# A change to a kernel

A Trainium2 kernel in raw Bass. Each change is traced through the code before it is run; then its result is given, and at the end why.

## The inputs

From the reference program:

~~~python
D_MODEL = 1024
BATCH = 1
SEQ = 512
DEPTH = 2
CHUNK = 64
EPS = 1e-6
HEAD_DIM = 64
H_A = D_MODEL // (2 * HEAD_DIM)
A_PREV_CHUNKS = 8
MAX_REL_DIST = 256
H_B = D_MODEL // (2 * HEAD_DIM)
H_B_KV = H_B // 4
B_WINDOW = 128
B_PREV_CHUNKS = B_WINDOW // CHUNK
ATTN_PROJ = 3 * H_A * HEAD_DIM + H_B * HEAD_DIM + 2 * H_B_KV * HEAD_DIM
D_INNER = 2 * D_MODEL
SSM_HEAD_DIM = 64
SSM_HEADS = D_INNER // SSM_HEAD_DIM
SSM_GROUPS = 4
SSM_STATE = 128
SSM_CONV = 4
SSD_CHUNK = 64
SSM_CONV_CH = D_INNER + 2 * SSM_GROUPS * SSM_STATE
SSM_PROJ = D_INNER + SSM_CONV_CH + SSM_HEADS
D_FF = ((8 * D_MODEL // 3 + 127) // 128) * 128
FFN_CONV = 3
N_A_LAYERS = DEPTH // 2
N_B_LAYERS = DEPTH - N_A_LAYERS
CONV_WIDTH = 31
DIFF_HEADS = 8
DIFF_HEAD_DIM = 64
DIFF_V_DIM = 2 * DIFF_HEAD_DIM
ROT_DIM = DIFF_HEAD_DIM // 4
ROPE_THETA = 500000.0
Q_BLOCK = 128
MEM_TOKENS = 256
MEM_HEADS = 4
MEM_HEAD_DIM = D_MODEL // MEM_HEADS
FFN_HIDDEN = -(-(8 * D_MODEL) // (3 * 256)) * 256
def setup_inputs(seed=0):
    out = dict(first_inputs(seed))
    for name, value in second_inputs(seed + 1).items():
        if name != "x":
            out[name + "_2"] = value
    return out
def setup_inputs(seed=0):
    import zlib
    import numpy as np
    out = dict(_drawn_inputs(seed))
    spreads = {}
    factors = {'q_norm_a': 7.153,
     'k_norm_a': 7.672,
     'q_norm_b': 5.0,
     'k_norm_b': 4.255,
     'ffn_conv_b': 3.245,
     'norm_mix_2': 5.823,
     'norm_mem_2': 8.0,
     'norm_ffn_2': 4.509,
     'norm_final_2': 25.63,
     'conv_b_pw1_2': 8.0,
     'conv_b_dw_2': 4.812,
     'conv_ln_g_2': 4.957,
     'conv_ln_b_2': 8.0,
     'conv_b_pw2_2': 5.491,
     'kv_norm_2': 6.828,
     'diff_lambda_q1_2': 3.634,
     'diff_lambda_k1_2': 7.067,
     'diff_lambda_k2_2': 7.846,
     'diff_subln_g_2': 170.124,
     'sinks': 64.0}
    for name, (base, spread) in spreads.items():
        noise = np.random.default_rng([zlib.crc32(name.encode()), seed]).standard_normal(out[name].shape)
        drawn = base * np.exp(spread * noise) if base else spread * noise
        out[name] = __import__('jax').numpy.asarray(drawn.astype(out[name].dtype))
    for name, factor in factors.items():
        out[name] = (out[name] * factor).astype(out[name].dtype)
    return out
~~~

## The kernel

This version passes the check below. Parts that the changes do not touch are left out, as marked.

~~~python
import math
from contextlib import ExitStack
import numpy as np
import concourse.bass as bass
from concourse import mybir
F32 = mybir.dt.float32
F32R = mybir.dt.float32r
BF16 = mybir.dt.bfloat16
I32 = mybir.dt.int32
ALU = mybir.AluOpType
ACT = mybir.ActivationFunctionType
AX_X = mybir.AxisListType.X
ds = bass.ds
P = 128
S = 512
D = 1024
KD = D // P
# ... lines 18 to 25 left out
M = 256
# ... lines 27 to 31 left out
BANKS = 4
# ... lines 33 to 35 left out
RING = 4
PROBS = 4
# ... lines 38 to 60 left out
NCST = sum(n for _, n in CONSTS)
# ... lines 62 to 69 left out
        self.slab0, self.chunk0 = slab0, chunk0
# ... lines 71 to 78 left out
        st = Stream(name, chunks, kc, slab, chunk)
# ... lines 80 to 104 left out
ALL = ("attn", "ffn0", "ssm", "ffn1", "conf", "mem0", "glu0", "diff", "mem1", "glu1", "final")
OF = {"attn": ("attn_in", "attn_out0", "attn_out1"), "ffn0": ("ffn_in0", "ffn_out0"), "ssm": ("ssm_in", "ssm_out"),
      "ffn1": ("ffn_in1", "ffn_out1"), "conf": ("pw1", "mem_k0", "mem_v0", "pw2"), "mem0": ("mem_q0", "mem_out0"),
      "glu0": ("glu_in0", "glu_out0"), "diff": ("diff_in", "mem_kv1", "diff_out"),
      "mem1": ("mem_q1", "mem_out1"), "glu1": ("glu_in1", "glu_out1"), "final": ()}
GAIN = {"attn": "norm_mix0", "ffn0": "norm_ffn0", "ssm": "norm_mix1", "ffn1": "norm_ffn1", "conf": "norm_mix2_0",
        "mem0": "norm_mem2_0", "glu0": "norm_ffn2_0", "diff": "kv_norm", "mem1": "norm_mem2_1",
        "glu1": "norm_ffn2_1", "final": "norm_final"}
def build(nc, A, out, stages=ALL):
# ... lines 114 to 116 left out
    with ExitStack() as ctx:
        sems = {}
        def sem(name):
            if name not in sems:
                sems[name] = ctx.enter_context(nc.semaphore(name))
            return sems[name]
        base = (nc.sbuf_base + 63) // 64 * 64
        cursor = [base]
        def sb(name, shape, dt=F32):
            t = nc.alloc_sbuf_tensor_at(name, list(shape), dt, offset=cursor[0])
            n = int(np.prod(shape[1:])) * (2 if dt == BF16 else 4)
            cursor[0] += (n + 31) // 32 * 32
            assert cursor[0] <= nc.sbuf_usable_end, (name, cursor[0] - nc.sbuf_usable_end)
            return t
# ... lines 131 to 147 left out
        acc = sb("acc", [P, S])
# ... lines 149 to 178 left out
        rel_t = sb("rel_t", [P, 8, 640])
# ... lines 180 to 182 left out
        cst = sb("cst", [P, NCST])
# ... lines 184 to 186 left out
        m_v = sb("m_v", [P, M // P, D])
        behind_m = cursor[0]
        cursor[0] = a_common
        d_q = sb("d_q", [P, KD, S])
        cursor[0] = behind_m
        d_k = sb("d_k", [P, RING, S])
# ... lines 193 to 199 stand in the diff
        lam_e = sb("lam_e", [P, 4])
        o_r = sb("o_r", [P, NT * KD])
        o_diag = a_pt_t
# ... lines 203 to 244 left out
        bank = [ctx.enter_context(nc.psum_tensor(f"bank{i}", [P, 512], F32)) for i in range(8)]
# ... lines 246 to 250 left out
        w_landed = [sem(f"w_landed{i}") for i in range(SLOTS)]
        w_split = sem("w_split")
        w_half = sem("w_half")
        w_used = sem("w_used")
        bank_free = sem("bank_free")
        const_first, const_in = sem("const_first"), sem("const_in")
        x_in = [sem(f"x_in{c}") for c in range(KD)]
        init_done = sem("init_done")
        x_sq, x_hi, x_lo, x_acc = (sem(n) for n in ("x_sq", "x_hi", "x_lo", "x_acc"))
        acc_zero = sem("acc_zero")
        nrm_sum, nrm_root, nrm_ready = (sem(n) for n in ("nrm_sum", "nrm_root", "nrm_ready"))
        dve_step = sem("dve_step")
        f_tap, f_conv, f_silu, f_prod, f_hi, f_lo = (sem(n) for n in ("f_tap", "f_conv", "f_silu", "f_prod", "f_hi", "f_lo"))
        out_ready, out_done = sem("out_ready"), sem("out_done")
        q_sq, q_sum, q_root, q_rec, q_bc, q_ready = (
            sem(n) for n in ("q_sq", "q_sum", "q_root", "q_rec", "q_bc", "q_ready"))
        b_score, b_max, b_exp, b_sink, b_turn, b_copied, b_pv, b_rec, b_otok, b_ot, b_oh, b_ol = (
            sem(n) for n in ("b_score", "b_max", "b_exp", "b_sink", "b_turn", "b_copied", "b_pv", "b_rec", "b_otok", "b_ot",
                             "b_oh", "b_ol"))
        v_turned, v_ready = sem("v_turned"), sem("v_ready")
        a_score, a_max, a_exp, a_prob, a_turn, a_pt, a_pv, a_oh, a_ol = (
            sem(n) for n in ("a_score", "a_max", "a_exp", "a_prob", "a_turn", "a_pt", "a_pv", "a_oh", "a_ol"))
        cst_in, cst_ready, sink_in, sink_ready, rel_done = (
            sem(n) for n in ("cst_in", "cst_ready", "sink_in", "sink_ready", "rel_done"))
        rel_in = [sem(f"rel_in{h}") for h in range(8)]
# ... lines 276 to 328 left out
        def released(k):
# ... lines 330 to 334 left out
            if kind == "values":
                return v_ready, 2 + VALUES.index(n) + 1
# ... lines 337 to 351 left out
        def mem_units():
            units, groups = [], []
            for h in range(KD // 2):
                first = len(units)
                for t in range(NT):
                    scores = [(m_q[:, 2 * h + k, t * P:(t + 1) * P], m_k[:, 2 * h + k, :], 0, M) for k in range(2)]
                    u = Unit(scores, M, 0.0625)
                    u.pv = [(m_v[:, kt, (2 * h + d) * P:(2 * h + d + 1) * P], kt, 2 * h + d, 0, P, t)
# ... lines 360 to 364 left out
        def diff_units():
            units, groups = [], []
            for h in range(KD):
                first = len(units)
                for t in range(NT):
                    nk = P * (t + 1)
                    for comp in range(2):
                        lo, hi = 64 * comp, 64 * comp + 64
                        u = Unit([(d_q[lo:hi, h, t * P:(t + 1) * P], d_k[lo:hi, h % RING, 0:nk], 0, nk),
                                  (ident_b[:], masks_b[:, 1, :], nk - P, P)], nk, 0.125)
                        u.pv = [(d_v[:, h % RING, kt * P:(kt + 1) * P], kt, h, 0, P, t) for kt in range(t + 1)]
# ... lines 376 to 378 left out
        UNITS["diff"] = diff_units()
# ... lines 380 to 404 left out
        def share_of(k):
            return s_ea0[:, k, :] if k < 2 else s_ea[:, k % 4, :]
        def conv_bank(p):
            return bank[4 + p % 3]
        m_landed, m_half, m_split = sem("m_landed"), sem("m_half"), sem("m_split")
        r_rot, r_t, r_c, r_done = sem("r_rot"), sem("r_t"), sem("r_c"), sem("r_done")
# ... lines 411 to 416 stand in the diff
            sem(n) for n in ("c_gate", "c_sig", "c_dia", "c_pe", "c_step", "c_done", "c_out"))
        c_msum, c_mrow, c_cent, c_csq, c_vsum, c_rec, c_norm, c_silu = (
            sem(n) for n in ("c_msum", "c_mrow", "c_cent", "c_csq", "c_vsum", "c_rec", "c_norm", "c_silu"))
        s_padded, s_tap, s_conv, s_v, s_e, s_e0, s_tp, s_tokd, s_eld = (
            sem(n) for n in ("s_padded", "s_tap", "s_conv", "s_v", "s_e", "s_e0", "s_tp", "s_tokd", "s_eld"))
        s_made, s_taken, s_state, s_xw_d, s_xd_d, s_scaled = (sem(n) for n in ("s_made", "s_taken", "s_state", "s_xw_d", "s_xd_d", "s_scaled"))
        s_bc, s_exp, s_mask, s_dec, s_cp, s_m, s_y, s_yb, s_yz, s_sq, s_sum, s_root, s_rec, s_dia, s_spread, s_yn = (
            sem(n) for n in ("s_bc", "s_exp", "s_mask", "s_dec", "s_cp", "s_m", "s_y", "s_yb", "s_yz", "s_sq", "s_sum",
                             "s_root", "s_rec", "s_dia", "s_spread", "s_yn"))
        s_part = sem("s_part")
        s_yh, s_yl, s_zd, s_split, s_low = (sem(n) for n in ("s_yh", "s_yl", "s_zd", "s_split", "s_low"))
        block = ctx.enter_context(nc.Block())
        @block.sync
        def _(sp):
            def load_stream(st):
                w = A["w_" + st.name]
                def turn(i, chunks):
                    for j in range(chunks):
                        for t in range(st.per):
# ... lines 436 to 439 left out
                            src = w[ds(4 * i + j, 1), :, ks] if not isinstance(i, int) \
                                else w[4 * i + j:4 * i + j + 1, :, ks]
                            sp.dma_start(w_raw[:, slot, 0:st.width], src.rearrange("a p n -> (a p) n")) \
# ... lines 443 to 451 left out
        def _(pool):
# ... lines 453 to 457 left out
            pool.affine_select(out=ident[:], in_=ident[:], compare_op=ALU.not_equal, fill=1.0, base=0,
# ... lines 459 to 464 left out
            def attn_stream(st):
                for c in range(st.chunks):
                    if 3 <= c < 11:
                        pool.dma_start(rel_t[:, c - 3, :], A["rel_t"][c - 3]).then_inc(rel_in[c - 3], 16)
                    if 6 <= c < 14:
# ... lines 470 to 473 left out
                        pool.tensor_scalar(rel_t[:, h, :], rel_t[:, h, :], 8.0, None, ALU.mult).then_inc(rel_done, 1)
                        pool.wait_ge(rel_done, 2 * h + 1)
                        pool.tensor_tensor(rel_t[:, h, S:], rel_t[:, h, S:], masks_b[:, 0, :], ALU.add).then_inc(rel_done, 1)
# ... lines 477 to 539 left out
            def ssm_scan():
                for n in range(KI):
# ... lines 542 to 548 left out
                    for g, r in items:
                        if r == 3:
                            ssm_inputs(g)
                        elif r == 5:
                            ssm_values(g)
                        elif r == 7:
# ... lines 555 to 562 left out
        def _(pe):
# ... lines 564 to 566 left out
            def gemm(st, hi, lo, n, ready, after=None, peel=0, tail=0, start=0, stop=None, after_i=None):
                def chunk(c, j, i):
                    b = bank[(st.chunk0 + j) % BANKS][:, 0:n]
# ... lines 570 to 594 left out
            def v_turn(src, v, new, n, bnk):
                pe.wait_ge(bank_free, new)
                pe.wait_ge(v_ready, v + 1)
# ... lines 598 to 600 left out
            def attention(units, groups, peers=1, out=None):
# ... lines 602 to 621 left out
                def turn(m):
                    u = units[peers * (m + 1) - 1]
                    src = a_prob_t[:, peers * m % PROBS, :]
# ... lines 625 to 662 left out
            def attn():
                st, first, wo = ST["attn_in"], ST["attn_out0"], ST["attn_out1"]
                x0 = KD * nrm[0]
                def projections():
                    for c in range(18):
# ... lines 668 to 670 left out
                        pe.wait_ge(bank_free, BANKS + place - 1)
# ... lines 672 to 682 left out
                    for c in range(KD):
# ... lines 684 to 686 left out
                        pe.wait_ge(bank_free, BANKS + place - 1)
# ... lines 688 to 699 left out
                def feed(n):
                    for _ in range(n):
                        next(work, None)
# ... lines 703 to 707 left out
                def spread(c):
                    g, i = place_of(c)
                    pe.wait_ge(q_rec, 2 * g + 2)
                    pe.matmul(bank[7][:], heads[:, i * P:(i + 1) * P], acc[0:32, :], start=True, stop=True).then_inc(q_bc, 1)
                def values(c):
                    pe.wait_ge(bank_free, BANKS + st.chunk0 + c + 1)
# ... lines 714 to 727 left out
                def score(m):
# ... lines 729 to 734 left out
                    for half in range(2):
                        lo, hi = 64 * half, 64 * half + 64
                        q = b_q[lo:hi, pair - 4 if is_rel(m) else 4 + pair, t * P:(t + 1) * P]
                        k = b_k[lo:hi, pair - 4 if is_rel(m) else 4, k0:k0 + nk]
# ... lines 739 to 749 left out
                def outputs(m):
                    pair, t = m // NT, m % NT
                    k0, nk = keys_of(m)
                    if t == 0:
                        pe.wait_ge(v_ready, 2 + 1 + max(pair - 3, 0))
# ... lines 755 to 757 left out
                    for half in range(2):
# ... lines 759 to 761 left out
                        for kt in range(nk // P):
                            v0 = k0 + kt * P + 64 * half
                            mm = pe.matmul(bank[6][:, o:o + 64], b_pt[:, u % 4, kt * P:(kt + 1) * P], b_v[:, vs, v0:v0 + 64],
                                           start=(kt == 0), stop=(kt == nk // P - 1), skip_group_check=True)
                    mm.then_inc(b_pv, 1)
                for x in range(SLOT0):
                    feed(EARLY[x])
# ... lines 769 to 772 left out
                for m in range(BM + 2):
                    if m < BM:
                        score(m)
                    for f in range(3):
                        x = SLOT0 + 3 * m + f
                        feed(attn_fed(x) - attn_fed(x - 1))
# ... lines 779 to 787 left out
            def mem(l):
                gemm(ST[f"mem_q{l}"], xh, xl, S, x_ready(KD * nrm[0]), first_sum, peel=4)
                keep_clock(6)
                pe.wait_ge(bank_free, BANKS + ST[f"mem_q{l}"].chunk0 + KD)
                pe.wait_ge(v_ready, 2 + vt[0])
# ... lines 793 to 795 left out
            def diff():
                st, kv, wo = ST["diff_in"], ST["mem_kv1"], ST["diff_out"]
                units, _ = UNITS["diff"]
                x0 = KD * nrm[0]
                u0, t0, g0, v0 = au[0], at[0], ag[0], vt[0]
                def chunk(st, c, hi, lo, n, ready):
# ... lines 802 to 804 left out
                    pe.wait_ge(bank_free, BANKS + place - 1)
                    pe.wait_ge(w_split, SLOTS + st.slab0 + c + 1)
                    for k in range(KD):
# ... lines 808 to 811 left out
                        pe.matmul(b, wh, lo[:, k, 0:n], start=False, stop=False)
# ... lines 813 to 829 left out
                    for c in range(KD, 2 * KD):
                        yield from chunk(kv, c, m_hi, m_lo, M, lambda k: None)
                work = projections()
# ... lines 833 to 849 stand in the diff
                def score(m):
                    if m % NT == 0:
                        pe.wait_ge(r_done, 2 + 2 * (m // NT + 1))
# ... lines 853 to 861 left out
                def turn(m):
                    src = a_prob_t[:, 2 * m % PROBS, :]
# ... lines 864 to 866 left out
                    for kt in range(m % NT + 1):
                        mm = pe.transpose(bank[4][:, kt * P:(kt + 1) * P], src[:, kt * P:(kt + 1) * P], ident[:])
                    mm.then_inc(a_turn, 1)
                def outputs(m):
                    h = m // NT
                    if m % NT == 0:
                        pe.wait_ge(v_ready, 2 + v0 + h + 1)
# ... lines 874 to 892 left out
                def turn_memory(c):
                    v = v0 + c
                    if c == KD:
                        pe.wait_ge(o_raw, KD)
                    pe.wait_ge(bank_free, BANKS + kv.chunk0 + c + 1)
                    pe.wait_ge(v_ready, v + 1)
                    src = d_turn[:, c % 2 * M:(c % 2 + 1) * M]
                    for t in range(M // P):
                        mm = pe.transpose(bank[5 + c % 2][:, t * P:(t + 1) * P], src[:, t * P:(t + 1) * P], ident[:])
                    mm.then_inc(v_turned, 1)
# ... lines 903 to 913 stand in the diff
                    if m < DM:
                        score(m)
# ... lines 916 to 928 stand in the diff
                        out(s - 2)
                    feed(n)
                feed(8 * 4 * KD)
                work = memory_values()
                for c in range(KD, 2 * KD):
                    feed(8)
# ... lines 935 to 947 left out
                pe.wait_ge(bank_free, BANKS + wo.chunk0)
                gemm(wo, oh, ol, S, lambda k: pe.wait_ge(a_ol, g0 + k + 1))
            def conf():
                st, mk, mv = ST["pw1"], ST["mem_k0"], ST["mem_v0"]
                x0, g0 = KD * nrm[0], ag[0]
                def chunk(st, c, hi, lo, n, ready):
                    place = st.chunk0 + c
                    b = bank[place % BANKS][:, 0:n]
# ... lines 956 to 958 left out
                    for k in range(KD):
# ... lines 960 to 963 left out
                        pe.matmul(b, wh, lo[:, k, 0:n], start=False, stop=False)
# ... lines 965 to 968 left out
                def values(half):
                    pe.wait_ge(bank_free, mv.chunk0 + 2 * half + 2)
                    for pair in range(KD // 2):
                        o = mv.slab0 + 4 * half + pair
                        pe.wait_ge(w_split, SLOTS + o + 1)
                        for t in range(M // P):
                            b = bank[(mv.chunk0 + 2 * half + t) % BANKS]
# ... lines 976 to 993 left out
                def feed(n):
                    for _ in range(n):
                        next(work, None)
# ... lines 997 to 999 left out
                def conv(p):
                    pe.wait_ge(bank_free, BANKS + st.chunk0 + 2 * p + 2)
# ... lines 1002 to 1021 left out
                for p in range(1, KD):
# ... lines 1023 to 1028 left out
                    elif p == KD - 2:
                        feed(KD)
                mean(KD - 3)
                feed(6 * KD)
                mean(KD - 2)
                feed(2 * KD)
                mean(KD - 1)
                for c in range(KD):
                    feed(1)
# ... lines 1038 to 1040 left out
                feed(2 * KD)
                gemm(ST["pw2"], oh, ol, S, lambda k: pe.wait_ge(a_ol, g0 + k + 1))
                ag[0] += KD
            def ssm():
                st = ST["ssm_in"]
                of = lambda t: slice(t * P, (t + 1) * P)
                def item(g, r):
# ... lines 1048 to 1053 left out
                    if r < 4 or r == 5:
                        src = s_xbc[:, 8 + 4 * g + r] if r < 4 else s_xbc[:, g]
                        for t in range(NT):
                            mm = pe.transpose(b[:, of(t)], src[:, of(t)], ident[:])
                    elif r == 4:
# ... lines 1059 to 1066 left out
                def after(c, j):
# ... lines 1068 to 1070 left out
                    if c == 31:
                        pe.wait_ge(s_v, 1)
                        for n, src in enumerate((s_dt[:, 0, :], s_acs, s_dt[:, 1, :])):
                            for t in range(NT):
                                pe.transpose(bank[4][:, (NT * n + t) * SSMH:(NT * n + t + 1) * SSMH], src[:, of(t)],
# ... lines 1076 to 1078 left out
                    if c == 26:
                        pe.wait_ge(bank_free, BANKS + st.chunk0 + 24)
# ... lines 1081 to 1110 left out
                def heads_out(f):
# ... lines 1112 to 1120 left out
                    for t in range(NT):
                        for half in range(2):
                            k, lo = 2 * f + half, 64 * half
# ... lines 1124 to 1126 left out
                        for half in range(2 if t else 0):
                            k, lo = 2 * f + half, 64 * half
# ... lines 1129 to 1145 left out
                pe.wait_ge(bank_free, BANKS + st.chunk0 + st.chunks)
# ... lines 1147 to 1169 left out
            def x_ready(base):
                return lambda k: pe.wait_ge(x_lo, base + k + 1)
            def norm_sum():
                nrm[0] += 1
                pe.wait_ge(x_acc, KD * nrm[0])
                pe.matmul(NORM_BANK[:], ones[:], acc[:], start=True, stop=True).then_inc(nrm_sum, 1)
# ... lines 1176 to 1184 left out
            for s in stages:
                if s == "attn":
                    attn()
                elif s.startswith("mem"):
                    mem(int(s[3]))
                elif s == "diff":
                    diff()
                elif s == "conf":
                    conf()
                elif s == "ssm":
                    ssm()
                elif s.startswith("ffn"):
                    ffn("ffn_in" + s[3], "ffn_out" + s[3])
                elif s.startswith("glu"):
                    ffn("glu_in" + s[3], "glu_out" + s[3])
                elif s == "final":
                    norm_sum()
        @block.vector
        def _(dve):
# ... lines 1204 to 1211 left out
            def add_square(k, j):
                dve.wait_ge(x_sq, k + 1)
                dve.wait_ge(x_acc, k)
                dve.tensor_tensor(acc[:], acc[:], sq[:, j % 2, :], ALU.add).then_inc(x_acc, 1)
            def zero_acc():
                if nrm[0]:
                    dve.wait_ge(nrm_sum, nrm[0])
                dve.memset(acc[:], 0.0).then_inc(acc_zero, 1)
# ... lines 1220 to 1225 left out
            def residual(st, gain, bias=None):
                zero_acc()
                k0 = KD * nrm[0]
                def chunk(c, j, i):
                    b = bank[(st.chunk0 + j) % BANKS]
# ... lines 1231 to 1235 left out
                    dve.wait_ge(bank_free, BANKS + st.chunk0 + c + 1)
# ... lines 1237 to 1243 left out
            def attention(units, groups, peers=1, out=None, lam=None):
# ... lines 1245 to 1248 left out
                for s_ in range(U + 6):
# ... lines 1250 to 1265 left out
                    if 0 <= r < U:
# ... lines 1267 to 1274 left out
                        elif r % 2 == 0:
                            step(dve.tensor_scalar(pr, pr, a_stat[:, 4, cs], None, ALU.mult))
                        else:
                            step(dve.tensor_scalar(a_stat[:, 4, cs], a_stat[:, 4, cs], lam, None, ALU.mult))
# ... lines 1279 to 1292 left out
            def mem(l, s):
                q = ST[f"mem_q{l}"]
                norm_recip()
                def query(c, j, i):
                    dve.wait_ge(w_used, SLOTS + q.slab0 + c + 1)
                    dve.tensor_tensor(row(m_q, c), bank[(q.chunk0 + j) % BANKS][:], rstd[:], ALU.mult)\
                        .then_inc(bank_free, 1)
                each(dve, KD, query)
                attention(*UNITS["mem"])
                residual(ST[f"mem_out{l}"], new_x(nxt[s]))
            def diff(s):
                st, kv = ST["diff_in"], ST["mem_kv1"]
# ... lines 1305 to 1311 stand in the diff
                c3 = float(np.float32(two_pi - c1 - c2))
# ... lines 1313 to 1319 stand in the diff
                    step(dve.tensor_scalar(turns, turns, magic, None, ALU.subtract))
                    for part in (c1, c2, c3):
                        step(dve.scalar_tensor_tensor(ang, turns, -part, ang, ALU.mult, ALU.add))
                    dve.tensor_scalar(ang, ang, 3.1415925, -3.1415925, ALU.min, ALU.max).then_inc(tab_red, 1)
                def tables():
                    dve.wait_ge(tab_sin, 2)
                    step(dve.tensor_tensor(turns, turns, turns, ALU.mult))
                    dve.tensor_scalar(cosine[:], turns, -2.0, 1.0, ALU.mult, ALU.add).then_inc(tab_done, 1)
# ... lines 1328 to 1335 left out
                def evict(c):
                    if c < 3 * KD:
# ... lines 1338 to 1340 left out
                        if c % 3 == 2:
                            if h:
                                dve.wait_ge(v_turned, v0 + h)
                            dst = d_turn
                        else:
                            dst = d_q[:, h, :] if c % 3 else d_k[:, h % RING, :]
# ... lines 1347 to 1353 left out
                    else:
                        dve.wait_ge(v_turned, v0 + c if c == KD else v0 + c - 1)
# ... lines 1356 to 1358 left out
                    while done[0] < min(diff_fed(m, f) // KD, 4 * KD):
                        evict(done[0])
                        done[0] += 1
# ... lines 1362 to 1370 stand in the diff
                    dve.tensor_tensor(dst, dst, c_rope, ALU.add).then_inc(r_done, 1)
                def peak(m):
                    for n in (2 * m, 2 * m + 1):
# ... lines 1374 to 1378 left out
                def weigh(m):
# ... lines 1380 to 1388 left out
                    step(dve.tensor_scalar(a_stat[:, 4, nx], a_stat[:, 4, nx], lam, None, ALU.mult))
                    dve.scalar_tensor_tensor(first, second, a_stat[:, 4, nx], first, ALU.mult, ALU.add)\
                        .then_inc(a_prob, 1)
                def raw(g):
                    dve.wait_ge(a_pv, t0 + NT * (g + 1))
                    dve.tensor_copy(d_q[:, g, :], bank[5][:]).then_inc(o_raw, 1)
# ... lines 1395 to 1400 left out
                def normed(g):
                    dve.wait_ge(o_bc, g + 1)
                    dve.scalar_tensor_tensor(d_q[:, g, :], d_q[:, g, :], col("subln"), bank[4 + 3 * (g % 2)][:],
                                             ALU.mult, ALU.mult).then_inc(o_new, 1)
                def lower(g):
# ... lines 1406 to 1411 stand in the diff
                    dve.scalar_tensor_tensor(ol[:, c, :], xt[:, c, :], col("norm_mix2_1", c),
                                             oh[:, c, :].bitcast(F32), ALU.mult, ALU.subtract).then_inc(y_lo, 1)
                angles()
# ... lines 1415 to 1420 stand in the diff
                rope(0, 1)
                done[0] = 3
# ... lines 1423 to 1457 left out
            def ssm(s):
# ... lines 1459 to 1461 left out
                def steps_in():
                    dve.wait_ge(w_used, SLOTS + st.slab0 + SSM_FIRST)
                    dve.wait_ge(bank_free, BANKS + st.chunk0 + SSM_FIRST - 1)
                    dve.tensor_tensor(t(0), bank[(st.chunk0 + SSM_FIRST - 1) % BANKS][0:32, :], rstd[0:32, :], ALU.mult)\
                        .then_inc(bank_free, 1)
                    dve.wait_ge(bank_free, BANKS + st.chunk0 + SSM_FIRST)
# ... lines 1468 to 1492 left out
                def halves():
# ... lines 1494 to 1496 left out
                    for lo in (32, 96):
                        dve.tensor_tensor(s_pair[lo:lo + 32, :], s_acs, s_pair[0:32, :].bitcast(F32), ALU.subtract)\
# ... lines 1499 to 1506 left out
                def taps(c, j, i):
                    b = bank[(st.chunk0 + j) % BANKS]
# ... lines 1509 to 1517 left out
                def gate(c, j, i):
# ... lines 1519 to 1521 left out
                    dve.tensor_tensor(row(s_z, c - SSM_FIRST), bank[(st.chunk0 + j) % BANKS][:], rstd[:], ALU.mult)\
# ... lines 1523 to 1597 left out
            def conf(s):
# ... lines 1599 to 1609 left out
                def entered(p):
                    dve.wait_ge(c_sig, p + 1)
                    dve.wait_ge(bank_free, BANKS + st.chunk0 + 2 * p + 1)
# ... lines 1613 to 1615 left out
                    dve.scalar_tensor_tensor(c_u[:, p % 4, CONVW - 1:], c_a[:, p % 2, :], col("pw1_b", 2 * p),
                                             bank[(st.chunk0 + 2 * p + 1) % BANKS][:], ALU.add, ALU.mult).then_inc(bank_free, 1)
                taken = [0]
                at_tap = {}
                def tap(p, n):
                    if n == 0:
                        dve.wait_ge(c_pe, p + 1)
                        dve.wait_ge(bank_free, BANKS + st.chunk0 + 2 * p + 2)
# ... lines 1624 to 1634 left out
                def key(c):
                    dve.wait_ge(w_used, SLOTS + mk.slab0 + c + 1)
                    dve.tensor_copy(m_k[:, c, :], bank[(mk.chunk0 + c) % BANKS][:, 0:M]).then_inc(bank_free, 1)
# ... lines 1638 to 1684 left out
            def attn(s):
# ... lines 1686 to 1775 left out
            def ffn(si, so, s, conv):
# ... lines 1777 to 1782 left out
                def pairs(i, jj):
# ... lines 1784 to 1796 left out
                    dve.wait_ge(bank_free, BANKS + st.chunk0 + 2 * p + 2)
# ... lines 1798 to 1808 left out
            dve.sem_inc(bank_free, BANKS)
            dve.sem_inc(w_split, SLOTS)
            dve.sem_inc(w_used, SLOTS)
            dve.sem_inc(v_ready, 2)
            dve.sem_inc(r_done, 2)
# ... lines 1814 to 1822 left out
            if set(stages) & {"attn", "diff", "ssm"}:
                dve.wait_ge(cst_in, 16)
                dve.tensor_copy(masks_b[:], cst[:, 0:3 * P].rearrange("p (a n) -> p a n", a=3)).then_inc(cst_ready, 1)
                dve.tensor_copy(pick[:], cst[:, 3 * P:3 * P + 64]).then_inc(cst_ready, 1)
                dve.tensor_copy(heads[:].rearrange("p (a n) -> p a n", n=64),
                                ident[0:32, 0:8].unsqueeze(2).broadcast_to([32, 8, 64])).then_inc(cst_ready, 1)
                dve.tensor_copy(alibi_b[:], cst[:, 3 * P + 64:].rearrange("p (a n) -> p a n", a=8)).then_inc(cst_ready, 1)
                dve.wait_ge(cst_ready, 5)
            nconv = 0
            for s in stages:
                if s == "attn":
                    attn(s)
                elif s.startswith("mem"):
                    mem(int(s[3]), s)
                elif s == "diff":
                    diff(s)
                elif s == "conf":
                    conf(s)
                elif s == "ssm":
                    ssm(s)
                elif s.startswith("ffn"):
                    ffn("ffn_in" + s[3], "ffn_out" + s[3], s, ("ffn_w" + s[3], "ffn_b" + s[3], nconv))
                    nconv += 1
                elif s.startswith("glu"):
                    ffn("glu_in" + s[3], "glu_out" + s[3], s, None)
                elif s == "final":
# ... lines 1849 to 1853 left out
        def _(act):
# ... lines 1855 to 1877 left out
            def residual(st, gain):
                k0 = KD * nrm[0]
                def chunk(c, j, i):
                    next_half(st, j, i)
                    act.wait_ge(bank_free, BANKS + st.chunk0 + c + 1)
# ... lines 1883 to 1928 left out
            a_aux = sem("a_aux")
# ... lines 1930 to 1936 left out
            def diff(s):
                st, kv = ST["diff_in"], ST["mem_kv1"]
                units, _ = UNITS["diff"]
                u0, t0, g0, v0 = au[0], at[0], ag[0], vt[0]
# ... lines 1941 to 1947 stand in the diff
                    o = st.slab0 + turned[0]
                    half(o, o % SLOTS, o // SLOTS + 1)
                    turned[0] += 1
# ... lines 1951 to 1956 stand in the diff
                def powers(m):
                    for n in (2 * m, 2 * m + 1):
# ... lines 1959 to 1971 left out
                def square(g):
# ... lines 1973 to 1975 left out
                    act.activation(sq[:, 0, :], d_q[:, g, :], ACT.Square).then_inc(o_sq, 1)
                def memory_value(c):
                    act.wait_ge(v_turned, v0 + c + 1)
                    act.activation(m_v[:, :, ds((c - KD) * P, P)],
                                   bank[5 + c % 2][:, 0:M].rearrange("p (a n) -> p a n", n=P), ACT.Copy)\
                        .then_inc(v_ready, 1)
                def upper(g):
                    act.wait_ge(o_new, g + 1)
                    act.activation(oh[:, g, :], d_q[:, g, :], ACT.Copy, scale=1.0 - LAMBDA_INIT)\
# ... lines 1985 to 1989 left out
                next_slab()
                norm_root()
# ... lines 1992 to 1999 stand in the diff
                        powers(m)
                    slabs_fed(m, 1)
# ... lines 2002 to 2004 left out
                        value(h)
                    slabs_fed(m, 2)
# ... lines 2007 to 2012 stand in the diff
                for c in range(KD, 2 * KD):
                    next_slab()
# ... lines 2015 to 2031 left out
            def ssm(s):
# ... lines 2033 to 2037 left out
                def taps(c, j, i):
                    b = bank[(st.chunk0 + j) % BANKS]
# ... lines 2040 to 2045 left out
                def decay_sums():
# ... lines 2047 to 2051 left out
                    for lo in (0, 64):
                        act.activation(s_pair[lo:lo + 32, :], s_acs, ACT.Copy).then_inc(s_split, 1)
                    for lo in range(0, P, 32):
                        act.activation(s_one[lo:lo + 32, :], ident[lo:lo + 32, lo:lo + 32], ACT.Copy).then_inc(s_split, 1)
                def gate(c, j, i):
# ... lines 2057 to 2061 left out
                    act.wait_ge(bank_free, BANKS + st.chunk0 + c + 1)
# ... lines 2063 to 2077 left out
                def taken(g, r):
# ... lines 2079 to 2085 left out
                    src = item_bank(g, r)[:]
                    if r < 4:
                        dst, src = s_xt[g % 2][:, :, r * P:(r + 1) * P], src.rearrange("p (a n) -> p a n", n=P)
                    else:
                        dst = {4: s_cb[g % 2][:], 5: s_xbc[:, g, :], 6: s_st[g % 2][:, 0, :]}[r]
                    act.activation(dst, src, ACT.Copy).then_inc(s_taken, 1)
# ... lines 2092 to 2132 left out
            def conf(s):
# ... lines 2134 to 2146 left out
                def gate(p):
                    act.wait_ge(c_gate, p + 1)
                    b = bank[(st.chunk0 + 2 * p + 1) % BANKS]
# ... lines 2150 to 2203 left out
            def attn(s):
# ... lines 2205 to 2210 left out
                def square(c):
                    n = NORMED.index(c)
                    g, i = place_of(c)
                    act.wait_ge(bank_free, BANKS + st.chunk0 + c + 1)
# ... lines 2215 to 2219 left out
                def rooted(g):
# ... lines 2221 to 2223 left out
                    act.activation(acc[0:32, :], bank[7][0:32, :], ACT.Sqrt, scale=1.0 / 64, bias=eps[0:32, 0:1])\
                        .then_inc(q_root, 1)
                def value(c):
                    act.wait_ge(v_turned, VALUES.index(c) + 1)
                    act.activation(b_v[:, value_slot(c), :], bank[7][:], ACT.Copy).then_inc(v_ready, 1)
# ... lines 2229 to 2291 left out
            def ffn(si, so, s, conv):
                norm_root()
                if s == "ffn1":
                    act.dma_start(m_in[:], A["memt"]).then_inc(m_landed, 16)
                f0 = ffns[0]
                ffns[0] += KF
                with act.Fori(0, KF // 2) as i:
                    for jj in range(2):
                        p = i * 2 + jj
                        next_half(ST[si], 2 * jj, i)
                        act.wait_ge(bank_free, BANKS + ST[si].chunk0 + 2 * p + 1)
# ... lines 2303 to 2318 left out
            if set(stages) & {"attn", "diff", "ssm"}:
                act.dma_start(cst[:], A["cst"]).then_inc(cst_in, 16)
            if "attn" in stages:
                act.dma_start(sink_c[:], A["sinks"].rearrange("(a n) -> a n", a=1).broadcast_to([P, 8]))\
# ... lines 2323 to 2330 left out
            for s in stages:
                if s == "attn":
                    attn(s)
                elif s.startswith("mem"):
                    mem(int(s[3]), s)
                elif s == "diff":
                    diff(s)
                elif s == "conf":
                    conf(s)
                elif s == "ssm":
                    ssm(s)
                elif s.startswith("ffn"):
                    ffn("ffn_in" + s[3], "ffn_out" + s[3], s, ("ffn_w" + s[3], "ffn_b" + s[3], k))
                    k += 1
                elif s.startswith("glu"):
                    ffn("glu_in" + s[3], "glu_out" + s[3], s, None)
                elif s == "final":
# ... lines 2348 to 2352 left out
def pack(w):
    k, n = w.shape
    if k % (SLAB * P) and k > SLAB * P:
        w = np.concatenate([w, np.zeros((-k % (SLAB * P), n), w.dtype)], 0)
# ... lines 2357 to 2360 left out
    return np.ascontiguousarray(w.reshape(k // (4 * P), 4, P, n // S, S).transpose(3, 0, 2, 1, 4)).reshape(-1, P, 4 * S)
def fcol(v):
    return np.ascontiguousarray(np.asarray(v).reshape(-1, P).T)
# ... lines 2364 to 2370 stand in the diff
    causal = np.where(m > p, MASKED, 0.0)
    decay = np.where(m < p, MASKED, 0.0)
    heads = (p // 64 + 30 == np.arange(64)[None, :]) * 1.0
    m = np.arange(256)[None, :]
    gone = ((p < 64) & (m >= 192)) | ((p >= 64) & (m < 64))
    alibi = [np.where(gone, MASKED, -8.0 * 2.0 ** -(h + 1) * np.abs(p - m + P)) for h in range(8)]
# ... lines 2377 to 2389 stand in the diff
    parts = [kb, qb[:, 0:P], vb, qb[:, P:]]
    for pair in range(4):
# ... lines 2392 to 2394 left out
def layout(I):
    A = {}
    A["cst"] = constants()
    reach = np.maximum(np.arange(640)[None, :] - np.arange(P)[:, None] - 256, 0)
    A["rel_t"] = np.ascontiguousarray(np.asarray(I["relpos_table"])[0][:, ::-1][:, reach])
    A["sinks"] = np.ascontiguousarray(np.asarray(I["sinks"][0]).reshape(2, 4).T.reshape(-1))
# ... lines 2401 to 2405 left out
    A["memt"] = np.ascontiguousarray(np.asarray(I["mem_2"])[0].T.reshape(KD, P, M).transpose(1, 0, 2))
# ... lines 2407 to 2414 left out
                                          heads(I["w_v_shared_2"])], 2).reshape(D, 3 * D))
    A["w_diff_out"] = pack(I["diff_w_o_2"][0])
# ... lines 2417 to 2423 stand in the diff
    A["w_ssm_in"] = pack(np.concatenate([bc, xs, dt, np.zeros((D, P - SSMH), np.float32), z], 1))
    A["w_ssm_out"] = pack(I["ssm_w_out"][0])
# ... lines 2426 to 2431 left out
    on_heads = lambda v: np.concatenate([v, np.zeros(P - SSMH, np.float32)])[:, None]
# ... lines 2433 to 2458 left out
    full = np.zeros((P, NCOL), np.float32)
# ... lines 2460 to 2467 left out
    A = layout({name: np.asarray(value) for name, value in inputs.items()})
# ... lines 2469 to 2475 left out
~~~

## The check

Each version is built for the chip and then run in the instruction-level simulator with its race detector on. The run must end, and the outputs must be finite and agree with the reference within bounds. A version can fail by a data race, a semaphore race, a deadlock, NaN or inf, wrong values, a read of memory that it has not written, or a refusal by the build. The simulator fills memory that was never written with NaN and refuses most reads of bytes that still belong to an earlier tile. The race detector takes semaphore waits and drains, with what follows from them, as order. Queue order serves between TensorE's matmuls and transposes, except in the row-tile case below; on another engine it does not order a compute instruction's write after an earlier compute instruction's read, whatever the distance. It also counts as data races, when nothing orders them, two engines on one PSUM bank and 32-partition quadrant, reads included; two matmuls from different row tiles of one tiling mode into one bank and quadrant; and two Pool instructions in which different Q7 cores both read or both write the same 16 partitions, the cores being counted from each operand's start partition. A wait on an engine's compute instruction covers its earlier compute instructions. Most reads of SBUF or PSUM bytes last written under another tensor's name are refused, padding included.

## Change 1, to the kernel above

~~~diff
--- before.py
+++ after.py
@@ -193,7 +193,7 @@
         d_v = sb("d_v", [P, RING, S])
         cosine = sb("cosine", [P, S])
         sine = sb("sine", [P, S])
-        rot = sb("rot", [P, P])
+        d_rot = m_v[:, :, 0:S]
         freq = sb("freq", [P, 1])
         lam_v = d_q[:, 0, 0:256].rearrange("p (a n) -> p a n", a=4)
         lam_t = d_q[:, 1, 0:128].rearrange("p (a n) -> p a n", a=2)
@@ -411,6 +411,7 @@
         y_hi, y_lo = sem("y_hi"), sem("y_lo")
         tab_in, tab_pos, tab_red, tab_sin, tab_done = (sem(n) for n in ("tab_in", "tab_pos", "tab_red", "tab_sin", "tab_done"))
         lam_in, lam_sum, lam_exp = sem("lam_in"), sem("lam_sum"), sem("lam_exp")
+        r_clear = sem("r_clear")
         o_dia, o_bc = sem("o_dia"), sem("o_bc")
         o_raw, o_sq, o_sum, o_root, o_new = (sem(n) for n in ("o_raw", "o_sq", "o_sum", "o_root", "o_new"))
         c_gate, c_sig, c_dia, c_pe, c_step, c_done, c_out = (
@@ -833,17 +834,10 @@
                 def feed(n):
                     for _ in range(n):
                         next(work, None)
-                def turn_rope(h, query):
-                    pe.wait_ge(bank_free, BANKS + st.chunk0 + 3 * h + query + 1)
-                    if query:
-                        pe.wait_ge(r_t, 2 * h + 1)
-                    elif h:
-                        pe.wait_ge(v_ready, 2 + v0 + h)
-                    src = d_q[:, h, :] if query else d_k[:, h % RING, :]
-                    pe.matmul(bank[6][:], rot[:], src, start=True, stop=True).then_inc(r_rot, 1)
                 def turn_value(h):
                     pe.wait_ge(bank_free, BANKS + st.chunk0 + 3 * h + 3)
-                    pe.wait_ge(r_t, 2 * h + 2)
+                    if h:
+                        pe.wait_ge(v_ready, 2 + v0 + h)
                     for t in range(NT):
                         mm = pe.transpose(bank[6][:, t * P:(t + 1) * P], d_turn[:, t * P:(t + 1) * P], ident[:])
                     mm.then_inc(v_turned, 1)
@@ -903,11 +897,7 @@
                 feed(8)
                 norm_sum()
                 feed(12)
-                pe.wait_ge(tab_done, 1)
-                turn_rope(0, 0)
-                feed(6)
-                turn_rope(0, 1)
-                feed(2)
+                feed(8)
                 for m in range(DM + 2):
                     i, s = m % NT, m // NT + 1
                     n = diff_fed(m, 1) - diff_fed(m, 0)
@@ -916,13 +906,9 @@
                     feed(n)
                     if i == 0 and s <= KD:
                         turn_value(s - 1)
-                    if i == 1 and s < KD:
-                        turn_rope(s, 0)
                     if 1 <= m <= DM:
                         turn(m - 1)
                     feed(n)
-                    if i == 2 and s < KD:
-                        turn_rope(s, 1)
                     if m >= 2:
                         outputs(m - 2)
                     if i == 3 and 2 <= s <= KD:
@@ -1305,7 +1291,7 @@
                 units, _ = UNITS["diff"]
                 u0, t0, g0, v0 = au[0], at[0], ag[0], vt[0]
                 lam = lam_e[:, 3:4]
-                c_rope = acc[:]
+                c_rope = bank[6][:]
                 two_pi = 2.0 * math.pi
                 c1 = 6.28125
                 c2 = float(np.float32(np.round((two_pi - c1) * 2 ** 21) / 2 ** 21))
@@ -1313,7 +1299,7 @@
                 magic = 1.5 * 2 ** 23
                 ang, turns = d_t[:, 0, :], d_t[:, 1, :]
                 def angles():
-                    dve.wait_ge(tab_in, 48)
+                    dve.wait_ge(tab_in, 32)
                     step(dve.tensor_copy(ang, pos_i))
                     step(dve.tensor_scalar(ang, ang, freq[:, 0:1], None, ALU.mult))
                     step(dve.tensor_scalar(turns, ang, 1.0 / two_pi, magic, ALU.mult, ALU.add))
@@ -1362,9 +1348,11 @@
                 def rope(h, query):
                     n = 2 * h + query
                     dst = d_q[:, h, :] if query else d_k[:, h % RING, :]
-                    dve.wait_ge(r_rot, n + 1)
+                    dve.wait_ge(r_rot, 64 * (n + 1))
+                    if h:
+                        dve.wait_ge(v_ready, 2 + v0 + h)
                     dve.wait_ge(r_done, 2 + n)
-                    dve.tensor_tensor(c_rope, bank[6][:], sine[:], ALU.mult).then_inc(r_t, 1)
+                    dve.tensor_tensor(c_rope, d_rot[:, n % 2, :], sine[:], ALU.mult).then_inc(r_t, 1)
                     dve.tensor_tensor(dst, dst, cosine[:], ALU.mult).then_inc(r_c, 1)
                     dve.wait_ge(r_c, n + 1)
                     dve.wait_ge(r_t, n + 1)
@@ -1406,6 +1394,7 @@
                     dve.wait_ge(a_oh, g0 + g + 1)
                     dve.scalar_tensor_tensor(ol[:, g, :], d_q[:, g, :], 1.0 - LAMBDA_INIT, oh[:, g, :].bitcast(F32),
                                              ALU.mult, ALU.subtract).then_inc(a_ol, 1)
+                dve.memset(d_rot, 0.0).then_inc(r_clear, 1)
                 mixing()
                 for c in range(KD):
                     dve.wait_ge(y_hi, c + 1)
@@ -1415,6 +1404,7 @@
                 norm_recip()
                 evict(0)
                 tables()
+                dve.wait_ge(tab_done, 1)
                 evict(1)
                 rope(0, 0)
                 evict(2)
@@ -1941,7 +1931,6 @@
                 ang, turns = d_t[:, 0, :], d_t[:, 1, :]
                 act.dma_start(pos_i, A["pos"].broadcast_to([P, S])).then_inc(tab_in, 16)
                 act.dma_start(freq[:], A["freq"]).then_inc(tab_in, 16)
-                act.dma_start(rot[:], A["rot"]).then_inc(tab_in, 16)
                 act.dma_start(d_q[:, 0, 0:256], A["lam"].broadcast_to([P, 256])).then_inc(lam_in, 16)
                 turned = [LEAD]
                 def next_slab():
@@ -1951,6 +1940,17 @@
                 def slabs_fed(m, f):
                     while turned[0] <= 4 * KD and diff_fed(m, f) >= KD * (turned[0] - LEAD) + 6:
                         next_slab()
+                def swap_halves(h, query):
+                    n = 2 * h + query
+                    act.wait_ge(bank_free, BANKS + st.chunk0 + 3 * h + query + 1)
+                    if n >= 2:
+                        act.wait_ge(r_t, n - 1)
+                    else:
+                        act.wait_ge(r_clear, 1)
+                    src = d_q[:, h, :] if query else d_k[:, h % RING, :]
+                    for lo in (0, 8, 64, 72):
+                        other = lo ^ 8
+                        act.dma_start(d_rot[lo:lo + 8, n % 2, :], src[other:other + 8, :]).then_inc(r_rot, 16)
                 def value(h):
                     act.wait_ge(v_turned, v0 + h + 1)
                     act.activation(d_v[:, h % RING, :], bank[6][:], ACT.Copy).then_inc(v_ready, 1)
@@ -1992,8 +1992,10 @@
                 act.wait_ge(tab_red, 1)
                 act.activation(sine[:], ang, ACT.Sin).then_inc(tab_sin, 1)
                 act.activation(turns, ang, ACT.Sin, scale=0.5).then_inc(tab_sin, 1)
+                swap_halves(0, 0)
                 next_slab()
                 next_slab()
+                swap_halves(0, 1)
                 for m in range(DM + 2):
                     i, h = m % NT, m // NT
                     if m < DM:
@@ -2007,6 +2009,8 @@
                     if i == 2 and h >= 1:
                         square(h - 1)
                     slabs_fed(m, 3)
+                    if i < 2 and h + 1 < KD:
+                        swap_halves(h + 1, i)
                 while turned[0] < 4 * KD + 1:
                     next_slab()
                 square(KD - 1)
@@ -2364,7 +2368,7 @@
 def interleave(w, half):
     k = w.shape[0]
     return np.ascontiguousarray(w.reshape(k, 2, half // P, P).transpose(0, 2, 1, 3)).reshape(k, 2 * half)
-EXTRA = {"ssm": ("cst",), "attn": ("cst", "rel_t", "sinks"), "conf": ("memt",), "diff": ("memt", "cst", "pos", "freq", "rot", "lam")}
+EXTRA = {"ssm": ("cst",), "attn": ("cst", "rel_t", "sinks"), "conf": ("memt",), "diff": ("memt", "cst", "pos", "freq", "lam")}
 def constants():
     p, m = np.arange(P)[:, None], np.arange(P)[None, :]
     chunk = np.where((p < 64) & (m >= 64), MASKED, 0.0)
@@ -2377,13 +2381,11 @@
     return np.concatenate([chunk, causal, decay, heads] + alibi, 1).astype(np.float32)
 def rotary():
     freq = np.zeros((P, 1), np.float32)
-    rot = np.zeros((P, P), np.float32)
     for base in (0, 64):
         for i in range(8):
-            freq[base + i] = freq[base + 8 + i] = 500000.0 ** (-i / 8)
-            rot[base + 8 + i, base + i] = -1.0
-            rot[base + i, base + 8 + i] = 1.0
-    return freq, rot
+            freq[base + 8 + i] = 500000.0 ** (-i / 8)
+            freq[base + i] = -freq[base + 8 + i]
+    return freq
 def attn_in_cols(w):
     qa, ka, va, qb, kb, vb = np.split(w, [512, 1024, 1536, 2048, 2176], axis=1)
     qb = qb.reshape(-1, 2, 4, 64).transpose(0, 2, 1, 3).reshape(-1, 512)
@@ -2417,7 +2419,7 @@
     A["pos"] = np.ascontiguousarray(I["positions_2"])
     A["lam"] = np.stack([I["diff_lambda_q1_2"][0], I["diff_lambda_k1_2"][0], I["diff_lambda_q2_2"][0],
                          I["diff_lambda_k2_2"][0]]).reshape(1, 256)
-    A["freq"], A["rot"] = rotary()
+    A["freq"] = rotary()
     A["w_pw1"] = pack(interleave(I["conv_w_pw1_2"][0], D))
     A["w_pw2"] = pack(I["conv_w_pw2_2"][0])
     z, xs, bc, dt = np.split(I["ssm_w_in"][0], [DIN, 2 * DIN, 2 * DIN + 2 * NGRP * NSTATE], axis=1)
~~~

### Trace

1. The hunks in order.
- Allocation: `rot` goes; `d_rot = m_v[:, :, 0:S]` is a [128, 2, 512] fp32 view of `m_v`.
- New semaphore `r_clear`.
- - PE: `turn_rope` goes, with its waits on `bank_free`, `r_t` and `v_ready`, and so does the wait on `tab_done`; `turn_value` now waits on `v_ready` instead of `r_t`. The feeds 6 + 2 become 8.
- DVE: `c_rope` moves from `acc` to `bank[6]`; `tab_in` is awaited at 32; `rope` waits `r_rot` at `64 * (n + 1)`, and `v_ready` for h > 0; a memset of `d_rot` and a wait on `tab_done` are added.
- ACT: the rot DMA goes; `swap_halves` issues four 8-partition DMAs per call, all on `r_rot`, from three places.
- Host: `rot` goes, and `freq` is negated on rows `base + i`.

2. Arithmetic. The removed matrix gave row `base+i` the value -src[base+8+i], and row `base+8+i` the value +src[base+i]. Now `other = lo ^ 8` maps 0 to 8, 8 to 0, 64 to 72 and 72 to 64, without sign. The sign comes from `freq[base + i] = -freq[base + 8 + i]`: sine is odd, and the cosine is 1 - 2 sin² of the half angle, so it does not change. Rows outside the 32 rotary rows have frequency 0, hence sine 0, and `d_rot` is 0 there from the memset. The values agree, and 0 * NaN is avoided.

3. `tab_in`: the position and frequency DMAs give 16 + 16 = 32, and `dve.wait_ge(tab_in, 32)` matches. The third increment left with its DMA. Closed.

4. Does the memset of `m_v` meet a reader in mem0? The DVE has passed `residual` of `mem_out0` and all of glu0 by then. Those depend on PE instructions later than the mem0 products that read `m_v`, and a wait on an engine's compute instruction covers its earlier compute instructions. At the other end, `memory_value` writes `m_v` only after `v_turned` from `turn_memory`, which waits `o_raw` at KD; the DVE's `raw` follows `a_pv`, and those products follow scores that waited for every `r_done`. All sixteen ropes have read `d_rot` by then. Both ends close. Accesses through `d_rot` go under the name `m_v`.

5. Bank 6 legality: the DVE may write fp32 to PSUM. The last add reads `dst` from SBUF and `c_rope` from PSUM, only one PSUM input, as the Trainium skill's PSUM page permits. In the first multiply both inputs are in SBUF.

6. Does `turn_value(h)` write bank 6 while the rope of the same h uses it, now that the wait `r_t, 2 * h + 2` is gone? In the PE loop `score(m)` stands ahead of `turn_value(s - 1)`. At m = 0 it waits `r_done` at 2 + 2 = 4; with the seed 2 that means rope(0,0) and rope(0,1) have both done their last add. At m = 4 it waits 6, ropes 2 and 3. At m = 28 it waits 18, ropes 14 and 15. `dve.tensor_tensor(dst, dst, c_rope, ALU.add).then_inc(r_done, 1)` is the last reader of bank 6, so this closes.

7. Does rope(h) overwrite bank 6 before ACT has read the value turned there? `dve.wait_ge(v_ready, 2 + v0 + h)` with h = 1 needs `value(0)`, which reads bank 6; with h = 7 it needs `value(6)`. Closed. Consecutive ropes are separated by `dve.wait_ge(r_done, 2 + n)`. `turn_memory` uses bank 6 after `o_raw`, which is later. The use of bank 6 before rope 0 lies in earlier stages, whose lines are left out in part.

8. Reuse of the two `d_rot` slots. Set n writes slot n % 2. For n = 2, `act.wait_ge(r_t, 1)` means rope 0 has read slot 0; for n = 15 it waits `r_t` at 14, rope 13. Sets 0 and 1 wait for `r_clear`, so they follow the memset. Source rows: set 0 waits bank_free at `BANKS + chunk0 + 1`, the eviction of chunk 0 into `d_k`; set 1 waits one more, the eviction of chunk 1 into `d_q`. These close as write-after-read and read-after-write orders.

9. Now the count on `r_rot`. Each set has four DMAs of 16, so 64. Rope n waits for 64(n + 1). Within one set alone, 64 requires all four. But can a later set be in flight at that wait? Run the first trip. The DVE does `evict(0)`, `tables()`, the `tab_done` wait, `evict(1)`, and then `rope(0, 0)`, which waits `r_rot >= 64`. ACT issues set 0, then two `next_slab()`, then `swap_halves(0, 1)`. Set 1 waits only on bank_free at `BANKS + chunk0 + 2`, given by `evict(1)`, and on `r_clear`, long given. Since n = 1 takes the else branch, there is no wait on `r_t` and none on `r_rot`.

10. Could the `next_slab()` calls make ACT wait for set 0? The shown line is `half(o, o % SLOTS, o // SLOTS + 1)`, and the rest of `half` is left out; its arguments concern a weight slab, and nothing printed ties it to `r_rot`. Nor does the eviction of chunk 1 help: it precedes rope(0,0) on the DVE, so it does not imply that the DVE has passed the wait for 64.

11. So eight DMAs on one semaphore can be outstanding while the DVE stands at 64. The Trainium skill's DMA page says that completion is not FIFO per issuing engine, and that two DMAs in flight on one semaphore can fill each other's count. For example, three DMAs of set 0 give 48 and one of set 1 gives 16: the wait passes although an 8-row block of slot 0 has not landed. The wait at 64 can therefore be met by different increments. If it passes early, rope(0,0) also multiplies `d_k[:, 0]` in place while a set 0 DMA may still be reading it.

12. Later trips: set 2 needs `evict(3)`, which follows rope(0,1) because `done[0] = 3` is set after it, so set 2 does not overlap the wait at 128. For sets 2 and 3, set 3 needs `r_t` at 2 and `evict(4)`; the order of that eviction against rope(1,0) is in lines left out. The first pair already suffices.

13. Deadlock: ACT now waits at the end of iterations i = 0 and 1 for chunk 3(h+1)+i. Whether the feed schedule has supplied it depends on `diff_fed`, which is left out; no cycle follows from the printed lines.

14. Weighing: arithmetic, bank 6, slot reuse and both ends of `m_v` hold. The fault is the single `r_rot` for two sets in flight, at rope(0,0), on the first head of diff. It is structural, since no wait separates set 1's increments from the wait for 64, and a race detector need not see an early pass to report it. The possible stale read is its consequence. The forecast is a semaphore race on `r_rot`, with a data race on `d_rot` or `d_k` as the alternative report.

Verdict before the run: it fails with a semaphore race (chance of passing: 7 in 100).

### Result

The version failed with a semaphore race.

~~~text
SemaphoreRace: DVE (I-15881) waits for semaphore $181 r_rot >= 64, which can be met by Activation (I-20527) (incremented it to 16), Activation (I-20528) (incremented it to 32), Activation (I-20529) (incremented it to 48), Activation (I-20530) (incremented it to 64) and also by Activation (I-20530) (incremented it to 64), Activation (I-20539) (incremented it to 80), Activation (I-20540) (incremented it to 96), Activation (I-20541) (incremented it to 112): on hardware the wait may pass after either.
~~~

## Trying a fix

Steps 9 to 11 found this fault: the DVE wait for `r_rot` at 64 counts I-20527 to I-20530, while I-20539 to I-20541 belong to `swap_halves(0, 1)`. One wait per set on ACT orders every later set, without spending another semaphore.

~~~diff
--- before.py
+++ after.py
@@ -1948,4 +1948,6 @@
                     else:
                         act.wait_ge(r_clear, 1)
+                    if n:
+                        act.wait_ge(r_rot, 64 * n)
                     src = d_q[:, h, :] if query else d_k[:, h % RING, :]
                     for lo in (0, 8, 64, 72):
~~~

Set n now starts only after all 64 * n earlier increments, so its own follow those that rope n - 1 counts; this covers the later pairs too. The awaited DMAs were already issued, so the new wait adds no cycle. What remains is a second fault the race hid: the bank_free waits of `swap_halves` against the left-out feed schedule, or an earlier user of bank 6. Both look likely sound, and a pass is expected. Chance of passing: 77 in 100.

The patched version passed the check.

The pass confirms that ordering each set behind the one before ends the race on `r_rot`, and that the added waits bring no deadlock; the patched version was not run on a chip. It cures the fault, since the later increments now follow the counted ones. It gives up the overlap of two sets in flight and holds ACT's later work until the earlier set has landed. The change's aim stays. The forecast rested in part on left-out lines, and the second fault that it named as remaining did not appear: the check found none.

## Why change 1 failed

The Trainium skill's DMA page decides the case: completion is not FIFO per issuing engine, and two DMAs in flight on one semaphore can fill each other's count. It reports stale reads on trn2, so a run on a chip could go wrong (not run): `rope(0, 0)` could multiply rows of `d_rot` not yet landed. In the kernel before change 1, `r_rot` counted PE matmuls, which complete in order.

The trace in hindsight. Steps 9 to 11 decided it and hold. Step 7 left bank 6's earlier use open, step 10 rested on the unprinted part of `half`, step 12 on the eviction order for set 3, and step 13 on `diff_fed`. The failing result settles step 10: nothing there orders set 1 behind the wait. The pass of the patched version settles steps 7 and 13 for the simulator, since it keeps those lines. Step 12's open order no longer matters to the count: set 3 now waits for set 2 to land.

To carry over. Where several DMAs increment one semaphore, check for each wait that every increment it does not count is ordered after the wait or after the increments that it counts. Look at the first uses of the buffers above all, where the reuse wait is skipped.
